# Start of the gate/up seven-product matmul: unit order of the first two weight groups, timing of the right-operand builds, and placement of the second norm's statistics

A Trainium2 kernel in Tile, reviewed for correctness before it was run.

## The reference

~~~python
import jax
import jax.numpy as jnp
from jax import lax
import numpy as np
D_MODEL = 2048
BATCH = 1
SEQ = 512
DEPTH = 1
CHUNK = 64
Q_BLOCK = 128
SB_HEAD_DIM = 64
SB_WIDTH = D_MODEL // 2
SB_HEADS = SB_WIDTH // SB_HEAD_DIM
CONV_GROUP_DIM = 64
CONV_WIDTH = D_MODEL // 4
CONV_GROUPS = CONV_WIDTH // CONV_GROUP_DIM
CONV_KERNEL = 31
SG_HEAD_DIM = 128
SG_WIDTH = D_MODEL // 4
SG_HEADS = SG_WIDTH // SG_HEAD_DIM
SG_CHUNK = 128
D_MIX = SB_WIDTH + CONV_WIDTH + SG_WIDTH
D_IN_PROJ = 3 * SB_WIDTH + 2 * CONV_WIDTH + 2 * SG_WIDTH
D_FF = ((8 * D_MODEL // 3 + 255) // 256) * 256
FFN_CONV_KERNEL = 3
EPS = 1e-6
kernel_name = 'hybrid_sb_conformer_sgmlp_block'
def rms_norm(x, g):
    xf = x.astype(jnp.float32)
    y = xf * lax.rsqrt(jnp.mean(xf * xf, axis=-1, keepdims=True) + EPS)
    return (y * g.astype(jnp.float32)).astype(x.dtype)
def head_rms_norm(x, n_heads, g):
    shp = x.shape
    y = rms_norm(x.reshape(shp[:-1] + (n_heads, shp[-1] // n_heads)), g.reshape(n_heads, -1))
    return y.reshape(shp)
def group_layer_norm(x, g, b, n_groups):
    shp = x.shape
    xf = x.astype(jnp.float32).reshape(shp[:-1] + (n_groups, shp[-1] // n_groups))
    mu = jnp.mean(xf, axis=-1, keepdims=True)
    var = jnp.mean(jnp.square(xf - mu), axis=-1, keepdims=True)
    y = ((xf - mu) * lax.rsqrt(var + EPS)).reshape(shp)
    return (y * g.astype(jnp.float32) + b.astype(jnp.float32)).astype(x.dtype)
def causal_depthwise_conv(x, w, b):
    k, c = w.shape
    y = lax.conv_general_dilated(
        x, w[:, None, :].astype(x.dtype), window_strides=(1,), padding=[(k - 1, 0)],
        dimension_numbers=('NWC', 'WIO', 'NWC'), feature_group_count=c)
    return y + b.astype(x.dtype)
def stick_breaking_attention(q, k, v):
    s_len, dh = q.shape[1], q.shape[3]
    scale = dh ** -0.5
    outs = []
    for blk in range(s_len // Q_BLOCK):
        q0 = blk * Q_BLOCK
        kend = q0 + Q_BLOCK
        qb = q[:, q0:kend].astype(jnp.float32)
        kb = k[:, :kend].astype(jnp.float32)
        vb = v[:, :kend]
        z = jnp.einsum('bqhd,bkhd->bhqk', qb, kb) * scale
        t_idx = q0 + jnp.arange(Q_BLOCK)[:, None]
        s_idx = jnp.arange(kend)[None, :]
        causal = s_idx < t_idx
        log_beta = jax.nn.log_sigmoid(z)
        log_1m_beta = jnp.where(causal, jax.nn.log_sigmoid(-z), 0.0)
        suffix = lax.cumsum(log_1m_beta, axis=3, reverse=True) - log_1m_beta
        w = jnp.where(causal, jnp.exp(log_beta + suffix), 0.0)
        outs.append(jnp.einsum('bhqk,bkhd->bqhd', w.astype(vb.dtype), vb))
    return jnp.concatenate(outs, axis=1)
def conformer_conv(glu_in, conv_w, conv_b, ln_g, ln_b):
    a, gate = glu_in[..., :CONV_WIDTH], glu_in[..., CONV_WIDTH:]
    h = a * jax.nn.sigmoid(gate)
    h = causal_depthwise_conv(h, conv_w, conv_b)
    h = group_layer_norm(h, ln_g, ln_b, CONV_GROUPS)
    return jax.nn.silu(h)
def chunked_spatial_gating(uv, v_norm, w_s, b_s):
    bsz, s_len, _ = uv.shape
    uv = jax.nn.gelu(uv)
    u, v = uv[..., :SG_WIDTH], uv[..., SG_WIDTH:]
    v = head_rms_norm(v, SG_HEADS, v_norm)
    v = v.reshape(bsz, s_len // SG_CHUNK, SG_CHUNK, SG_HEADS, SG_HEAD_DIM)
    pos_chunk = jnp.arange(SG_CHUNK) // CHUNK
    allowed = pos_chunk[None, :] <= pos_chunk[:, None]
    w = jnp.where(allowed[None], w_s, 0.0).astype(v.dtype)
    mixed = jnp.einsum('hij,bnjhc->bnihc', w, v) + b_s.T.astype(v.dtype)[:, :, None]
    return u * mixed.reshape(bsz, s_len, SG_WIDTH)
def setup_inputs(seed: int = 0) -> dict:
    key = jax.random.key(seed)
    ks = jax.random.split(key, 19)
    f32 = jnp.float32
    def nrm(k, shape, scale):
        return jax.random.normal(k, shape, f32) * scale
    def gain(k, shape):
        return 1.0 + 0.02 * jax.random.normal(k, shape, f32)
    return {
        'x': nrm(ks[0], (BATCH, SEQ, D_MODEL), 1.0),
        'mix_norm': gain(ks[1], (DEPTH, D_MODEL)),
        'w_in': nrm(ks[2], (DEPTH, D_MODEL, D_IN_PROJ), D_MODEL ** -0.5),
        'conv_w': nrm(ks[3], (DEPTH, CONV_KERNEL, CONV_WIDTH), CONV_KERNEL ** -0.5),
        'conv_b': nrm(ks[4], (DEPTH, CONV_WIDTH), 0.02),
        'conv_ln_g': gain(ks[5], (DEPTH, CONV_WIDTH)),
        'conv_ln_b': nrm(ks[6], (DEPTH, CONV_WIDTH), 0.02),
        'sg_v_norm': gain(ks[7], (DEPTH, SG_WIDTH)),
        'sg_w': nrm(ks[8], (DEPTH, SG_HEADS, SG_CHUNK, SG_CHUNK), SG_CHUNK ** -0.5),
        'sg_b': gain(ks[9], (DEPTH, SG_HEADS, SG_CHUNK)),
        'merge_norm': gain(ks[10], (DEPTH, D_MIX)),
        'w_out': nrm(ks[11], (DEPTH, D_MIX, D_MODEL), D_MIX ** -0.5),
        'ffn_norm': gain(ks[12], (DEPTH, D_MODEL)),
        'w_gate': nrm(ks[13], (DEPTH, D_MODEL, D_FF), D_MODEL ** -0.5),
        'w_up': nrm(ks[14], (DEPTH, D_MODEL, D_FF), D_MODEL ** -0.5),
        'ffn_conv_w': nrm(ks[15], (DEPTH, FFN_CONV_KERNEL, D_FF), FFN_CONV_KERNEL ** -0.5),
        'ffn_conv_b': nrm(ks[16], (DEPTH, D_FF), 0.02),
        'w_down': nrm(ks[17], (DEPTH, D_FF, D_MODEL), D_FF ** -0.5),
        'final_norm': gain(ks[18], (D_MODEL,)),
    }
def reference(x, mix_norm, w_in, conv_w, conv_b, conv_ln_g, conv_ln_b, sg_v_norm, sg_w, sg_b,
              merge_norm, w_out, ffn_norm, w_gate, w_up, ffn_conv_w, ffn_conv_b, w_down, final_norm):
    bsz, s_len, _ = x.shape
    o_k = SB_WIDTH
    o_v = 2 * SB_WIDTH
    o_cv = 3 * SB_WIDTH
    o_sg = o_cv + 2 * CONV_WIDTH
    for l in range(DEPTH):
        h = rms_norm(x, mix_norm[l])
        proj = jnp.einsum('bsd,de->bse', h, w_in[l])
        q = proj[..., :o_k].reshape(bsz, s_len, SB_HEADS, SB_HEAD_DIM)
        k = proj[..., o_k:o_v].reshape(bsz, s_len, SB_HEADS, SB_HEAD_DIM)
        v = proj[..., o_v:o_cv].reshape(bsz, s_len, SB_HEADS, SB_HEAD_DIM)
        y_sb = stick_breaking_attention(q, k, v).reshape(bsz, s_len, SB_WIDTH)
        y_cv = conformer_conv(proj[..., o_cv:o_sg], conv_w[l], conv_b[l], conv_ln_g[l], conv_ln_b[l])
        y_sg = chunked_spatial_gating(proj[..., o_sg:], sg_v_norm[l], sg_w[l], sg_b[l])
        g = merge_norm[l]
        y = jnp.concatenate([
            head_rms_norm(y_sb, SB_HEADS, g[:SB_WIDTH]),
            head_rms_norm(y_cv, CONV_GROUPS, g[SB_WIDTH:SB_WIDTH + CONV_WIDTH]),
            head_rms_norm(y_sg, SG_HEADS, g[SB_WIDTH + CONV_WIDTH:]),
        ], axis=-1)
        x = x + jnp.einsum('bse,ed->bsd', y, w_out[l])
        h = rms_norm(x, ffn_norm[l])
        gate = causal_depthwise_conv(jnp.einsum('bsd,df->bsf', h, w_gate[l]), ffn_conv_w[l], ffn_conv_b[l])
        up = jnp.einsum('bsd,df->bsf', h, w_up[l])
        x = x + jnp.einsum('bsf,fd->bsd', jax.nn.silu(gate) * up, w_down[l])
    return rms_norm(x, final_norm)
_first_inputs = setup_inputs
def setup_inputs(seed=0):
    import zlib
    import numpy as np
    out = dict(_first_inputs(seed))
    spreads = {}
    factors = {'mix_norm': 2.936,
     'conv_b': 3.645,
     'conv_ln_g': 6.354,
     'conv_ln_b': 7.063,
     'sg_v_norm': 8.0,
     'sg_b': 8.0,
     'merge_norm': 3.748,
     'ffn_norm': 5.073,
     'ffn_conv_b': 7.139,
     'final_norm': 2.843}
    for name, (base, spread) in spreads.items():
        noise = np.random.default_rng([zlib.crc32(name.encode()), seed]).standard_normal(out[name].shape)
        drawn = base * np.exp(spread * noise) if base else spread * noise
        out[name] = jnp.asarray(drawn.astype(out[name].dtype))
    for name, factor in factors.items():
        out[name] = (out[name] * factor).astype(out[name].dtype)
    return out
_narrow_inputs = setup_inputs
def setup_inputs(seed=0):
    out = dict(_narrow_inputs(seed))
    wider = {'conv_ln_g': 4.73, 'conv_ln_b': 4.08, 'sg_v_norm': 6.24, 'sg_b': 7.52, 'final_norm': 3.2}
    for name, times in wider.items():
        mean = out[name].mean()
        out[name] = (mean + times * (out[name] - mean)).astype(out[name].dtype)
    return out
_drawn_inputs = setup_inputs
def setup_inputs(seed=0):
    import zlib
    import numpy as np
    out = dict(_drawn_inputs(seed))
    spreads = {}
    factors = {}
    for name, (base, spread) in spreads.items():
        noise = np.random.default_rng([zlib.crc32(name.encode()), seed]).standard_normal(out[name].shape)
        drawn = base * np.exp(spread * noise) if base else spread * noise
        out[name] = jnp.asarray(drawn.astype(out[name].dtype))
    for name, factor in factors.items():
        out[name] = (out[name] * factor).astype(out[name].dtype)
    return out
~~~

## The kernel before

This version passed the check below.

Parts that the change does not touch are left out, as marked.

~~~python
import math
from contextlib import ExitStack
import concourse.bass as bass
import concourse.tile as tile
from concourse import mybir
from concourse.masks import make_identity
from concourse._compat import with_exitstack
F32 = mybir.dt.float32
F32R = mybir.dt.float32r
AF = mybir.ActivationFunctionType
ALU = mybir.AluOpType
P = 128
S = 512
D = 2048
KT = D // P
NT = S // P
DFF = 5632
NF = DFF // P
SBW = 1024
O_K, O_V, O_CV, O_SG = 1024, 2048, 3072, 4096
CVW = 512
SGW = 512
TAPS = 31
EPS = 1e-6
SLACK = 1.0
GELU_C = math.sqrt(2.0 / math.pi)
class Issue:
    RATE = {"scalar": (0.2, 0.00083), "vector": (0.12, 0.00104), "gpsimd": (0.15, 0.0012)}
    OPS = {
# ... lines 30 to 63 left out
    def need(self, cond):
        while not cond():
            t = min(self.tasks, key=lambda t: (t[0], t[1]))
            self.clock = max(self.clock, t[0])
# ... lines 68 to 94 left out
):
# ... lines 96 to 100 left out
    const = ctx.enter_context(tc.tile_pool(name="const", bufs=1))
    up_stage, mix_stage, gating_stage = ExitStack(), ExitStack(), ExitStack()
    act = up_stage.enter_context(tc.tile_pool(name="act", bufs=32))
    wp = mix_stage.enter_context(tc.tile_pool(name="wp", bufs=3))
    sb = gating_stage.enter_context(tc.tile_pool(name="sb", bufs=1))
    dram = ctx.enter_context(tc.tile_pool(name="dram", bufs=1, space=bass.MemoryType.DRAM))
    psum = ctx.enter_context(tc.tile_pool(name="psum", bufs=1, space=bass.MemoryType.PSUM))
    NS2K = 39
    def s2k(name, dt=F32):
        return sb.tile([P, S], dt, tag="s2k", bufs=NS2K, name=name)
    def mm(name):
        return psum.tile([P, S], F32, tag="mm", bufs=4, name=name)
    def zz(name):
        return psum.tile([P, S], F32, tag="zz", bufs=4, name=name)
    zfree = [4]
    def zget(name):
        while zfree[0] == 0:
            yield 0.3
        zfree[0] -= 1
        return zz(name)
    def zput():
        zfree[0] += 1
    def act_tile(name):
        return act.tile([P, S], F32R, tag="act", name=name)
# ... lines 125 to 137 left out
    ident = const.tile([P, P], F32, name="ident")
    make_identity(nc, ident)
    rows_m = const.tile([16, P], F32, name="rows_m")
    nc.scalar.dma_start(out=rows_m, in_=mix_norm[0].rearrange("(k p) -> k p", p=P))
    def columns(rows, n, name):
        ps = zz(f"ps_{name}")
        transpose(ps[:, 0:n], rows, ident[0:n, 0:n])
        t = const.tile([P, n], F32, name=name)
# ... lines 146 to 150 left out
    ones_f = const.tile([P, P], F32, name="ones_f")
    pool.memset(ones_f, 1.0)
    neghalf = const.tile([P, 1], F32, name="neghalf")
    pool.memset(neghalf, -0.5)
    eps_t = const.tile([P, 1], F32, name="eps_t")
# ... lines 156 to 158 left out
    SB_KT = list(range(8))
    OUT_ORDER = list(range(8, 12)) + SB_KT + list(range(12, 16))
# ... lines 161 to 170 left out
    NG = NF // 4
# ... lines 172 to 174 left out
    def w_load(i):
        if i < len(plan):
            src, k0, nk, c0, ncol = plan[i]
            raws[i] = wp.tile([P, nk, ncol], F32, tag="raw", bufs=3, name="w_raw")
# ... lines 179 to 181 left out
            )
    def split(hi, lo, src, hi_eng=None, lo_eng=None):
        if hi_eng is None:
            act_.copy(hi, src)
        else:
            hi_eng.tensor_copy(hi, src)
        return (lo_eng or vec).tensor_tensor(out=lo, in0=src, in1=hi.bitcast(F32), op=ALU.subtract)
    def w_split(j):
# ... lines 190 to 193 left out
        hi = wp.tile([P, nk, ncol], F32R, tag="whi", bufs=4, name="w_hi")
        lo = wp.tile([P, nk, ncol], F32R, tag="wlo", bufs=4, name="w_lo")
# ... lines 196 to 209 left out
    def mm3(o, lh, ll, rh, rl, first, last):
        matmul(o, lh, rh, first, False)
        matmul(o, lh, rl, False, False)
        return matmul(o, ll, rh, False, last)
    def proj_t(h, hook=None):
        banks = [mm("pt") for _ in range(2)]
        for kt in range(KT):
# ... lines 217 to 260 left out
    def rstd_cols(out_, in_, n):
        pool.tensor_scalar(out=out_, in0=in_, scalar1=1.0 / n, scalar2=EPS, op0=ALU.mult, op1=ALU.add)
        return pool.tensor_tensor(out=out_, in0=out_, in1=neghalf.to_broadcast(list(out_.shape)), op=ALU.pow)
    def rstd_wide(out_, ms):
        act_.activation(out_, ms, AF.Ln, bias=eps_t)
# ... lines 266 to 275 left out
    def token_stats(name, junk_tile):
        ssq = const.tile([P, NT, 4], F32, name=f"ssq_{name}")
        rs = const.tile([P, NT], F32, name=f"rstd_{name}")
# ... lines 279 to 287 left out
    def token_row(rs, name):
        ps = zz("ps_row")
        for tt in range(NT):
            dg = const.tile([P, P], F32, tag="diag", bufs=2, name="diag")
# ... lines 292 to 295 left out
        r = const.tile([P, S], F32, name=f"row_{name}")
# ... lines 297 to 319 left out
    rows_a = const.tile([48, P], F32, name="rows_a")
# ... lines 321 to 324 left out
    rows_c = const.tile([TAPS * 4, P], F32, name="rows_c")
    nc.sync.dma_start(out=rows_c, in_=conv_w[0].rearrange("k (c p) -> (k c) p", p=P))
    rows_f = [const.tile([2 * NF, P], F32, name=f"rows_f{i}") for i in range(2)]
# ... lines 328 to 330 left out
    sgb = const.tile([P, SGW], F32, name="sgb")
    nc.sync.dma_start(out=sgb, in_=sg_b[0].rearrange("h i -> (h i)").partition_broadcast(P))
    hT = load_transposed(xblk[0], 0, zz, 0)
    for j in range(3):
        w_split(j)
    def next_x(kt):
        if kt % 4 == 1 and kt < 12:
            hT.extend(load_transposed(xblk[kt // 4 + 1], kt // 4 + 1, zz, 0))
    cols_a, cols_c, cols_f = None, None, None
    def gains(kt):
        nonlocal cols_a, cols_c, cols_f
        if kt == 0:
            cols_a = columns(rows_a, 48, "cols_a")
            cols_c = columns(rows_c, TAPS * 4, "cols_c")
            cols_f = [columns(rows_f[i], 2 * NF, f"cols_f{i}") for i in range(2)]
    ones128 = const.tile([P, P], F32R, name="ones128")
# ... lines 347 to 351 left out
    ones64 = const.tile([P, P], F32R, name="ones64")
# ... lines 353 to 359 left out
    tri = const.tile([P, P], F32R, name="tri")
# ... lines 361 to 368 left out
    mask = const.tile([P, 3 * P], F32R, name="mask")
    pool_copy(mask, mask_f)
    ident_r = const.tile([P, P], F32R, name="ident_r")
    pool_copy(ident_r, ident)
    negones = const.tile([P, P], F32R, name="negones")
    pool.tensor_scalar(out=negones, in0=ones_f, scalar1=-1.0, scalar2=0.0, op0=ALU.mult, op1=ALU.add)
    rstd1, add1, fin1 = token_stats("x", lambda: s2k("junk"))
    row1 = [None]
    def stats_x():
        for tt in range(NT):
# ... lines 379 to 382 left out
        yield 2.0
        row1[0] = token_row(rstd1, "x")
    iss.spawn(stats_x())
    Yn = [None] * KT
    def col_sum(o, ones, t):
        hi, lo = s2k("cs_hi", F32R), s2k("cs_lo", F32R)
# ... lines 389 to 458 left out
    for half in range(2):
        banks = proj_t(hT, next_x if half == 0 else None)
        if half == 0:
            gains(0)
            iss.need(lambda: row1[0] is not None)
        a_sb, _ = by_row(banks, "cv_a")
        g_sb, w = by_row(proj_t(hT), "cv_g")
        iss.spawn(glu(a_sb, g_sb), w)
    def evac_v(banks):
        tiles = []
        for tt in range(NT):
            vf = sb.tile([P, 256], F32, tag="vf", bufs=2, name="vf")
            src = banks[tt // 2][:, (tt % 2) * 256 : (tt % 2) * 256 + 256]
            act_.activation(vf, src, AF.Copy, scale=rstd1[:, tt : tt + 1])
            v = sb.tile([P, 4, 2, 64], F32R, tag="v", bufs=8, name="v")
# ... lines 474 to 478 left out
    HALF = [(slice(0, 64), slice(64, 128)), (slice(64, 128), slice(0, 64))]
# ... lines 480 to 502 left out
    SEGS = {"C": ((3, 0, 256), (2, 256, 256)), "B": ((1, 0, 128),), "A": ((0, 0, 0),)}
    REAL = {"C": slice(128, 512), "B": slice(0, 384), "A": slice(0, 512)}
# ... lines 505 to 525 left out
    def bank_chain(hd, bank):
# ... lines 527 to 552 left out
        hd.sp[bank] = e
        if bank != "A":
            iss.spawn(add_later(hd, bank, e))
        yield 0.2
        wt = s2k("w")
        hd.exps += 1
        w = act_.activation(wt[:, real], z[:, real], AF.Exp)
        yield w
        zput()
        wh, wl = s2k("wt_hi", F32R), s2k("wt_lo", F32R)
        if bank == "C":
            pool.memset(wh[:, 0:P].bitcast(F32), 0.0)
            pool.memset(wl[:, 0:P].bitcast(F32), 0.0)
        yield split(wh[:, real], wl[:, real], wt[:, real], hi_eng=vec) + SLACK
        if bank == "C":
            hd.av = yield from zget("av")
        while hd.av is None:
            yield 0.3
        for pi, part in enumerate((wh, wl)):
            for n, (j, c, t0) in enumerate(segs):
                matmul(
                    hd.av[:, t0:S], hd.v[j][:, hd.h % 4].rearrange("p a d -> p (a d)"), part[:, c : c + S - t0],
                    bank == "C" and n == 0 and pi == 0, False,
                )
        hd.done += 1
    ypairs = {}
    def merge_av(hd):
        while hd.done < 3:
            yield 0.3
        if hd.h % 2 == 0:
            ypairs[hd.h // 2] = s2k("ypair")
        y = ypairs[hd.h // 2]
        a, b = HALF[hd.h % 2]
        yield 0.2
        yield act_.copy(y[a, :], hd.av[b, :])
        w = vec.tensor_tensor(out=y[a, :], in0=y[a, :], in1=hd.av[a, :], op=ALU.add)
        merged[0] += 1
        yield w
        zput()
        if hd.h % 2 == 1:
            yield from finish(hd.h // 2, y, ones64)
    def attention_worker():
        for h in range(16):
            while len(heads_in) <= h:
                yield 1.0
            started[0] += 1
            hd = Head()
            hd.h, (hd.q, hd.k, hd.v) = h, heads_in[h]
            hd.z, hd.sp, hd.exps, hd.done, hd.av, hd.summed = {}, {}, 0, 0, None, []
            for i, bank in enumerate("CBA"):
                iss.spawn(bank_chain(hd, bank), 1.4 * i)
            iss.spawn(merge_av(hd), 1.0)
            while hd.av is None:
                yield 0.3
    iss.spawn(attention_worker())
    for g in range(4):
        banks = proj_n(hT)
        iss.need(lambda: merged[0] >= 4 * (g - 1))
        v = evac_v(banks)
        banks = proj_t(hT)
        qf = [s2k("q_f") for _ in range(2)]
        for m in range(2):
            vec.scalar_tensor_tensor(
                out=qf[m], in0=banks[m], scalar=0.125, in1=row1[0], op0=ALU.mult, op1=ALU.mult
            )
        kf, w = by_row(proj_t(hT), "k_f")
        iss.spawn(stack_group(qf, kf, v), w)
    wst = const.tile([P, 4, P], F32, name="wst")
    wraw = s2k("wraw")
    nc.scalar.dma_start(out=wraw.rearrange("p (h j) -> p h j", h=4), in_=sg_w[0].rearrange("h i j -> i h j"))
    def gate_weights():
        yield 6.0
        ps = yield from zget("ps_ws")
        for h in range(4):
            transpose(ps[:, h * P : (h + 1) * P], wraw[:, h * P : (h + 1) * P], ident)
        yield 0.2
        w = vec.tensor_copy(wst, ps.rearrange("p (h i) -> p h i", h=4))
        yield w
        zput()
        pool.memset(wst[64:128, :, 0:64], 0.0)
    iss.spawn(gate_weights())
    mixed = [None] * 4
    def gate_v(half):
        st = sb.tile([P, NT, 2], F32, tag="sgst", bufs=2, name="sgst")
        for tt in range(NT):
            dst = vn[tt][:, 256 * half : 256 * half + 256]
            for i in range(2):
                junk = sb.tile([P, P], F32, tag="sgj", bufs=2, name="sgj")
                w = act_.activation(junk, dst[:, i * P : (i + 1) * P], AF.Square, accum_out=st[:, tt, i : i + 1])
        yield w
        yield rstd_cols(st, st, P)
        for tt in range(NT):
            for i in range(2):
                sl = vn[tt][:, (2 * half + i) * P : (2 * half + i + 1) * P]
                w = vec.tensor_scalar(out=sl, in0=sl, scalar1=st[:, tt, i : i + 1], scalar2=None, op0=ALU.mult)
            yield w
        for h in (2 * half, 2 * half + 1):
            mx = yield from zget("mixed")
            for n in range(NT):
                matmul(
                    mx[:, n * P : (n + 1) * P], vn[n][:, h * P : (h + 1) * P], wst[:, h, :], True, True, f32=True
                )
            yield 0.2
            Y = s2k("sg_y")
            w = vec.scalar_tensor_tensor(
                out=Y.rearrange("p (n i) -> p n i", n=NT), in0=mx.rearrange("p (n i) -> p n i", n=NT),
                scalar=gcol(60 + h), in1=sgb[:, None, h * P : (h + 1) * P].to_broadcast([P, NT, P]),
                op0=ALU.mult, op1=ALU.add,
            )
            yield w
            zput()
            mixed[h] = Y
    def gate_u(half, u):
        for i in range(2):
            h = 2 * half + i
            while mixed[h] is None:
                yield 0.3
            yield vec.tensor_tensor(out=mixed[h], in0=mixed[h], in1=u[i], op=ALU.mult)
            iss.spawn(finish(12 + h, mixed[h], ones128))
    vn = [s2k("sg_v") for _ in range(NT)]
    for half in range(2):
        banks = proj_n(hT)
        for tt in range(NT):
            dst = vn[tt][:, 256 * half : 256 * half + 256]
            src = banks[tt // 2][:, (tt % 2) * 256 : (tt % 2) * 256 + 256]
            w = act_.activation(dst, src, AF.Gelu_apprx_tanh, scale=rstd1[:, tt : tt + 1])
        exp_ln_table()
        iss.spawn(gate_v(half), w)
    yT = {}
    def out_operand(kt):
        iss.need(lambda: Yn[kt] is not None)
        hi, lo = act_tile("yT_hi"), act_tile("yT_lo")
        split(hi, lo, Yn[kt])
        yT[kt] = (hi, lo)
    def first_operands(kt):
        if kt in (4, 7, 10, 13):
            out_operand(OUT_ORDER[len(yT)])
    for half in range(2):
        u, _ = by_row(proj_t(hT, first_operands if half else None), "sg_u")
        for t in u:
            w = act_.activation(t, t, AF.Gelu_apprx_tanh)
        exp_ln_table()
        iss.spawn(gate_u(half, u), w)
    rstd2, add2, fin2 = token_stats("x1", lambda: tmp("junk"))
    x1 = [[None] * NT for _ in range(4)]
    x1_dram = [[dram.tile([P, S], F32, name=f"x1_{nb}_{tt}") for tt in range(NT)] for nb in range(4)]
    def right_pool(stage, name, **k):
        return stage.enter_context(tc.tile_pool(name=name, bufs=1, side="right", reuse_waits="tile", **k))
    x1_stage = ExitStack()
    def open_up_stage():
        nonlocal tmp_pool, raw_pool, x1_pool, act2
        gating_stage.close()
        tmp_pool = right_pool(up_stage, "tmp")
        raw_pool = right_pool(up_stage, "raw")
        act2 = right_pool(up_stage, "act2")
        x1_pool = right_pool(x1_stage, "x1")
    tmp_pool = raw_pool = x1_pool = act2 = None
    def tmp(name):
        return tmp_pool.tile([P, S], F32, tag="tmp", bufs=12, name=name)
    groups = [(w, 256 * fp) for fp in range(NF // 2) for w in (w_gate, w_up)]
    blk = {}
    def blk_load(g):
        if g < len(groups):
            src, c0 = groups[g]
            for h in range(2):
                for q in range(2):
                    t = raw_pool.tile([P, 4, 256], F32, tag="raw", bufs=6, name="b_raw")
                    k0 = (8 * h + 4 * q) * P
                    nc.sync.dma_start(
                        out=t, in_=src[k0 : k0 + 4 * P, c0 : c0 + 256].rearrange("(k p) c -> p k c", p=P)
                    )
                    blk[g, h, q] = t
    HT = S // 2
    R, fa, late = {}, {}, [0]
    def r_tile(name, first=False):
        if first:
            return act2.tile([P, S], F32R, tag="ra", bufs=16, name=name)
        late[0] += 1
        if late[0] <= 32:
            return act_tile(name)
        return act2b.tile([P, S], F32R, tag="rb", bufs=8, name=name)
    def turned(kt, tag_fn, name):
        ps = tag_fn("ps_tr")
        for tt in range(NT):
            transpose(ps[:, tt * P : (tt + 1) * P], x1[kt // 4][tt][:, (kt % 4) * P : (kt % 4 + 1) * P], ident)
        f = tmp(name)
        act_.activation(f, ps, AF.Copy, scale=gcol(32 + kt))
        return f
    def halves_of(t):
        return t[:, 0:HT], t[:, HT:S]
    def build_a(j, tag_fn):
        fa[j] = f = turned(j, tag_fn, "f_a")
        hi, lo = r_tile("ra_hi", True), r_tile("ra_lo", True)
        f0, f1 = halves_of(f)
        for at, name in enumerate(("R11", "T1")):
            if at:
                vec.tensor_tensor(out=f0, in0=f1, in1=f0, op=ALU.subtract)
            h, l = halves_of(hi)[at], halves_of(lo)[at]
            split(h, l, f0)
            R[name, j] = (h, l)
    def build_b(j, tag_fn):
        f, t = turned(j + 8, tag_fn, "f_b"), tmp("t_b")
        t1, r12 = halves_of(fa.pop(j))
        r21, r22 = halves_of(f)
        t2, t3 = halves_of(t)
        hi, lo = r_tile("rb_hi"), r_tile("rb_lo")
        split(hi, lo, f)
        R["R21", j], R["R22", j] = zip(halves_of(hi), halves_of(lo))
        pool.tensor_tensor(out=t3, in0=r22, in1=r12, op=ALU.subtract)
        vec.tensor_tensor(out=t2, in0=r22, in1=t1, op=ALU.subtract)
        hi, lo = r_tile("rc_hi"), r_tile("rc_lo")
        split(hi, lo, t)
        R["T2", j], R["T3", j] = zip(halves_of(hi), halves_of(lo))
        vec.tensor_tensor(out=r21, in0=r21, in1=t2, op=ALU.subtract)
        h, l = halves_of(r_tile("rd"))
        split(h, l, r21)
        R["T4", j] = (h, l)
    WHEN = {1: {3: 0, 6: 1, 9: 2, 12: 3}, 2: {3: 4, 6: 5, 9: 6, 12: 7}, 3: {6: 0, 9: 1, 12: 2, 14: 3}}
    for nb in range(4):
        tag_fn, other = (mm, zz) if nb % 2 == 0 else (zz, mm)
        banks = [tag_fn("po") for _ in range(NT)]
        for n, kt in enumerate(OUT_ORDER):
            if nb == 0 and n + 4 < KT:
                out_operand(OUT_ORDER[n + 4])
            rows_by_weight(banks, yT[kt], n == 0, n == KT - 1)
            if nb == 0 and n == KT - 5:
                open_up_stage()
            if n in WHEN.get(nb, ()):
                (build_b if nb == 3 else build_a)(WHEN[nb][n], other)
            if n == KT - 5:
                for tt in range(NT):
                    x1[nb][tt] = x1_pool.tile([P, S], F32, tag="x1", bufs=8, name="x1")
                    nc.sync.dma_start(out=x1[nb][tt], in_=x[tt * P : (tt + 1) * P, nb * S : (nb + 1) * S])
        for tt in range(NT):
            vec.tensor_tensor(out=x1[nb][tt], in0=x1[nb][tt], in1=banks[tt], op=ALU.add)
            add2(tt, nb, x1[nb][tt])
            nc.sync.dma_start(out=x1_dram[nb][tt], in_=x1[nb][tt])
        if nb == 2:
            blk_load(0)
    mix_stage.close()
    sp = up_stage.enter_context(tc.tile_pool(name="split", bufs=1, reuse_waits="tile"))
    SEQ = (
        ("L11", "R11"), ("S1", "T1"), ("L12", "R21"), ("S3", "T3"), ("S2", "T2"), ("S4", "R22"), ("L22", "T4"),
    )
    UNITS = [(g, i, q) for g in range(len(groups)) for i in range(7) for q in range(2)]
    sums, parts = {}, {}
    def raw_block(g, name, q):
        return blk[g, int(name[2]) - 1, q][:, :, (int(name[1]) - 1) * P : int(name[1]) * P]
    def operand(g, name, q):
        return raw_block(g, name, q) if name[0] == "L" else sums[g, name, q]
    SUMS = {
        "S1": ("L21", "L22", ALU.add), "S3": ("L11", "L21", ALU.subtract),
        "S2": ("S1", "L11", ALU.subtract), "S4": ("L12", "S2", ALU.subtract),
    }
    def make_sum(n):
        g, i, q = UNITS[n]
        name = SEQ[i][0]
        if name in SUMS:
            a, b, op = SUMS[name]
            if g == 1 and name == "S1":
                t = tmp("b_sum").rearrange("p (k c) -> p k c", k=4)
            else:
                t = sp.tile([P, 4, P], F32, tag="sum", bufs=5, name="b_sum")
            pool.tensor_tensor(out=t, in0=operand(g, a, q), in1=operand(g, b, q), op=op)
            sums[g, name, q] = t
    def make_split(n):
        g, i, q = UNITS[n]
        if i == 0 and q == 0 and g > 0:
            blk_load(g + 1)
        hi = sp.tile([P, 4, P], F32R, tag="bhi", bufs=5, name="b_hi")
        lo = sp.tile([P, 4, P], F32R, tag="blo", bufs=4, name="b_lo")
        src = operand(g, SEQ[i][0], q)
        if SEQ[i][0] in SUMS:
            hp = zz("b_hp").rearrange("p (k c) -> p k c", k=4)
            act_.copy(hi, src)
            act_.copy(hp.bitcast(F32R), src)
            vec.tensor_tensor(out=lo, in0=src, in1=hp, op=ALU.subtract)
        else:
            split(hi, lo, src)
        parts[n] = (hi, lo)
    def fcol(k, f):
        return cols_f[k // 2][:, (k % 2) * NF + f : (k % 2) * NF + f + 1]
    t_dram = [dram.tile([P, S], F32, name=f"t_{f}") for f in range(NF)]
    sil = {}
    def gate_out(f, c):
        vec.tensor_tensor(out=c, in0=c, in1=row2, op=ALU.mult)
        s = tmp("ff_c")
        yield
        act_.activation(s, c, AF.Identity, bias=fcol(3, f), scale=fcol(2, f))
        yield
        for k in (1, 0):
            sh = 2 - k
            vec.scalar_tensor_tensor(
                out=s[:, sh:S], in0=c[:, 0 : S - sh], scalar=fcol(k, f), in1=s[:, sh:S],
                op0=ALU.mult, op1=ALU.add,
            )
            yield
        yield
        act_.activation(s, s, AF.Silu)
        yield
        pool.tensor_tensor(out=s, in0=s, in1=row2, op=ALU.mult)
        sil[f] = s
    def up_out(f, c):
        yield
        pool.tensor_tensor(out=c, in0=c, in1=sil.pop(f), op=ALU.mult)
        nc.sync.dma_start(out=t_dram[f], in_=c)
    AHEAD, SUM_AHEAD = 4, 6
    banks_of, outs_of = {}, {}
    def product(n):
        g, i, q = UNITS[n]
        if g not in banks_of:
            b1, b2 = mm("pt"), mm("pt")
            banks_of[g] = (*halves_of(b1), *halves_of(b2))
            outs_of[g] = (tmp("ff_g0"), tmp("ff_g1"))
        X, Y, Z1, Z2 = banks_of[g]
        acc = (X, Z1, Y, Z2, X, Z1, Z2)[i]
        hi, lo = parts.pop(n)
        for kk in range(4):
            rh, rl = R[SEQ[i][1], 4 * q + kk]
            mm3(acc, hi[:, kk, :], lo[:, kk, :], rh, rl, i < 2 and q == 0 and kk == 0, q == 1 and kk == 3)
        if q == 0:
            return
        (c11, c12), (c21, c22) = (halves_of(c) for c in outs_of[g])
        f0 = 2 * (g // 2)
        out_fn = gate_out if g % 2 == 0 else up_out
        if i == 2:
            act_.copy(c11, X)
            vec.tensor_tensor(out=c11, in0=c11, in1=Y, op=ALU.add)
        elif i == 3:
            vec.tensor_copy(c22, Z1)
            vec.tensor_tensor(out=c22, in0=c22, in1=Z2, op=ALU.add)
        elif i == 4:
            u_of[g] = tmp("ff_u")[:, 0:HT]
            act_.copy(u_of[g], X)
            vec.tensor_tensor(out=c22, in0=c22, in1=u_of[g], op=ALU.add)
        elif i == 5:
            vec.tensor_tensor(out=c12, in0=u_of[g], in1=Z1, op=ALU.add)
            out_steps.append(out_fn(f0, outs_of[g][0]))
        elif i == 6:
            vec.tensor_tensor(out=c21, in0=u_of[g], in1=Z2, op=ALU.add)
            out_steps.append(out_fn(f0 + 1, outs_of[g][1]))
    u_of = {}
    out_steps = []
    def run_steps():
        for st in list(out_steps):
            if next(st, st) is st:
                out_steps.remove(st)
    order = list(range(len(UNITS)))
    order[:28] = [*range(0, 4), *range(14, 18), *range(4, 14), *range(18, 28)]
    for n in range(SUM_AHEAD):
        make_sum(order[n])
    blk_load(1)
    for n in range(AHEAD):
        make_split(order[n])
    for j in range(4, 8):
        build_b(j, zz)
        if j == 5:
            x1_stage.close()
            act2b = right_pool(up_stage, "act2b")
    for tt in range(NT):
        fin2(tt)
    row2 = token_row(rstd2, "x1")
    for n, u in enumerate(order):
        if n + SUM_AHEAD < len(order):
            make_sum(order[n + SUM_AHEAD])
        if n + AHEAD < len(order):
            make_split(order[n + AHEAD])
        product(u)
        run_steps()
    while out_steps:
        run_steps()
    up_stage.close()
    d_stage = ctx.enter_context(ExitStack())
    dp = d_stage.enter_context(tc.tile_pool(name="down", bufs=1, reuse_waits="tile"))
    dplan = [(f, nb) for kg in range(4) for nb in range(4) for f in range(10 * kg, 10 * kg + 10, 2)]
    dplan += [(f, nb) for nb in range(4) for f in (40, 42)]
    n_steps = 2 * 16 * 5
    raw_d, halves_d, t_parts = {}, {}, {}
    def dn_load(i):
        if i < len(dplan):
            f, nb = dplan[i]
            raw_d[i] = dp.tile([P, 2, S], F32, tag="raw", bufs=4, name="w_raw")
            nc.sync.dma_start(
                out=raw_d[i],
                in_=w_down[f * P : (f + 2) * P, nb * S : (nb + 1) * S].rearrange("(k p) c -> p k c", p=P),
            )
    def big(name):
        return dp.tile([P, S], F32R, tag="big", bufs=52, name=name)
    def dn_split(j):
        i, s = divmod(j, 2)
        if i >= len(dplan):
            return
        if j < n_steps:
            hi = dp.tile([P, S], F32R, tag="whi", bufs=4, name="w_hi")
            lo = dp.tile([P, S], F32R, tag="wlo", bufs=4, name="w_lo")
        else:
            hi, lo = big("w_hi"), big("w_lo")
        split(hi, lo, raw_d[i][:, s, :])
        halves_d[j] = (hi, lo)
        if s == 1:
            del raw_d[i]
            dn_load(i + 4)
    t_raw = {}
    def t_load(f):
        if f < NF:
            t_raw[f] = dp.tile([P, S], F32, tag="t_raw", bufs=4, name="t_raw")
            nc.sync.dma_start(out=t_raw[f], in_=t_dram[f])
    def t_split(f):
        if f < NF:
            hi, lo = big("t_hi"), big("t_lo")
            split(hi, lo, t_raw.pop(f))
            t_parts[f] = (hi, lo)
            t_load(f + 4)
    for f in range(4):
        t_load(f)
        dn_load(f)
    t_next = 0
    for _ in range(4):
        t_split(t_next)
        t_next += 1
    for j in range(3):
        dn_split(j)
    x1 = [[dp.tile([P, S], F32, name=f"x2_{nb}_{tt}") for tt in range(NT)] for nb in range(4)]
    j = 0
    n_last = n_steps
    for kg in range(4):
        for nb in range(4):
            banks = [(mm if nb % 2 else zz)("pd") for _ in range(NT)]
            if kg == 0:
                for tt in range(NT):
                    nc.sync.dma_start(out=x1[nb][tt], in_=x1_dram[nb][tt])
            for f in range(10 * kg, 10 * kg + 10):
                if t_next < min(NF, 10 * kg + 24) and (t_next < 10 * kg + 10 or j % 2 == 0):
                    t_split(t_next)
                    t_next += 1
                if j + 3 < n_steps:
                    dn_split(j + 3)
                elif n_last < 2 * len(dplan):
                    dn_split(n_last)
                    n_last += 1
                hi, lo = halves_d.pop(j)
                j += 1
                for tt in range(NT):
                    ts_ = slice(tt * P, (tt + 1) * P)
                    th, tl = t_parts[f]
                    mm3(banks[tt], th[:, ts_], tl[:, ts_], hi, lo, f == 10 * kg, f == 10 * kg + 9)
            for tt in range(NT):
                vec.tensor_tensor(out=x1[nb][tt], in0=x1[nb][tt], in1=banks[tt], op=ALU.add)
    gain = [dp.tile([P, S], F32, name=f"gain{nb}") for nb in range(4)]
    for nb in range(4):
        nc.sync.dma_start(out=gain[nb], in_=final_norm[nb * S : (nb + 1) * S].partition_broadcast(P))
    rstd3, add3, _ = token_stats("o", lambda: dp.tile([P, S], F32, tag="junk", bufs=2, name="junk"))
    ms3 = const.tile([P, NT, 4], F32, name="ms3")
    for tt in range(NT):
        ts_ = slice(tt * P, (tt + 1) * P)
        for nb in range(4):
            bank = mm("pl") if tt % 2 == 0 else zz("pl")
            for f in range(4):
                while n_last <= min(n_steps + 4 * nb + f + 3, n_steps + 15):
                    dn_split(n_last)
                    n_last += 1
                hi, lo = halves_d[n_steps + 4 * nb + f]
                th, tl = t_parts[NF - 4 + f]
                mm3(bank, th[:, ts_], tl[:, ts_], hi, lo, f == 0, f == 3)
            o = x1[nb][tt]
            vec.tensor_tensor(out=o, in0=o, in1=bank, op=ALU.add)
            ss = add3(tt, nb, o)
            pool.tensor_scalar(
                out=ms3[:, tt, nb : nb + 1], in0=ss, scalar1=1.0 / D,
                scalar2=ms3[:, tt, nb - 1 : nb] if nb else EPS, op0=ALU.mult, op1=ALU.add,
            )
            vec.tensor_tensor(out=o, in0=o, in1=gain[nb], op=ALU.mult)
        r = rstd3[:, tt : tt + 1]
        pool.tensor_tensor(out=r, in0=ms3[:, tt, 3:4], in1=neghalf, op=ALU.pow)
        for nb in range(4):
            o = x1[nb][tt]
            if nb % 2 == 0:
                vec.tensor_scalar(out=o, in0=o, scalar1=r, scalar2=None, op0=ALU.mult)
            else:
                act_.activation(o, o, AF.Copy, scale=r)
            nc.sync.dma_start(out=out[ts_, nb * S : (nb + 1) * S], in_=o)
_INS = ['x', 'mix_norm', 'w_in', 'conv_w', 'conv_b', 'conv_ln_g', 'conv_ln_b', 'sg_v_norm', 'sg_w', 'sg_b',
        'merge_norm', 'w_out', 'ffn_norm', 'w_gate', 'w_up', 'ffn_conv_w', 'ffn_conv_b', 'w_down', 'final_norm']
_OUTS = [((1, 512, 2048), 'float32')]
def kernel(**inputs):
    import numpy as _np
    import concourse.bacc as _bacc
    import concourse.tile as _tile
    from concourse import mybir as _mybir
    from concourse.bass_utils import run_bass_kernel_spmd as _run
    nc = _bacc.Bacc("TRN2", target_bir_lowering=False, num_devices=1)
    arrays, args = {}, []
    for name in _INS:
        a = _np.ascontiguousarray(inputs[name])
        arrays[f"in_{name}_dram"] = a
        args.append(nc.dram_tensor(f"in_{name}_dram", a.shape, _mybir.dt.from_np(a.dtype), kind="ExternalInput").ap())
    for i, (shape, dtype) in enumerate(_OUTS):
        dt = _mybir.dt.from_np(_np.dtype(dtype))
        args.append(nc.dram_tensor(f"out_{i}_dram", shape, dt, kind="ExternalOutput").ap())
    with _tile.TileContext(nc) as tc:
        trunk_kernel(tc, *args)
    r = _run(nc, [arrays], core_ids=[0])
    got = tuple(r.results[0][f"out_{i}_dram"] for i in range(len(_OUTS)))
    return got[0]
~~~

## The change

The change shortens the stall between the output projection and the gate/up products. Only the right-hand operands of the first K half-block are needed at first, so `build_b(5)` to `build_b(7)`, the last column block's sums of squares and `row2` move into the product loop through `more_rows`. The first 28 units are reordered so that four q=0 units of groups 0 and 1 (4, 6, 18, 20) run while the remaining operands are built. The builds in the last output block start earlier, and the `ff_g0`/`ff_g1` tiles are taken only when first needed.

~~~diff
--- before.py
+++ after.py
@@ -749,10 +749,12 @@
                 vec.tensor_tensor(out=f0, in0=f1, in1=f0, op=ALU.subtract)
             h, l = halves_of(hi)[at], halves_of(lo)[at]
             split(h, l, f0)
             R[name, j] = (h, l)
-    def build_b(j, tag_fn):
-        f, t = turned(j + 8, tag_fn, "f_b"), tmp("t_b")
+    def build_b(j, tag_fn, f=None):
+        if f is None:
+            f = turned(j + 8, tag_fn, "f_b")
+        t = tmp("t_b")
         t1, r12 = halves_of(fa.pop(j))
         r21, r22 = halves_of(f)
         t2, t3 = halves_of(t)
         hi, lo = r_tile("rb_hi"), r_tile("rb_lo")
@@ -766,9 +768,9 @@
         vec.tensor_tensor(out=r21, in0=r21, in1=t2, op=ALU.subtract)
         h, l = halves_of(r_tile("rd"))
         split(h, l, r21)
         R["T4", j] = (h, l)
-    WHEN = {1: {3: 0, 6: 1, 9: 2, 12: 3}, 2: {3: 4, 6: 5, 9: 6, 12: 7}, 3: {6: 0, 9: 1, 12: 2, 14: 3}}
+    WHEN = {1: {3: 0, 6: 1, 9: 2, 12: 3}, 2: {3: 4, 6: 5, 9: 6, 12: 7}, 3: {2: 0, 5: 1, 8: 2, 11: 3}}
     for nb in range(4):
         tag_fn, other = (mm, zz) if nb % 2 == 0 else (zz, mm)
         banks = [tag_fn("po") for _ in range(NT)]
         for n, kt in enumerate(OUT_ORDER):
@@ -784,9 +786,10 @@
                     x1[nb][tt] = x1_pool.tile([P, S], F32, tag="x1", bufs=8, name="x1")
                     nc.sync.dma_start(out=x1[nb][tt], in_=x[tt * P : (tt + 1) * P, nb * S : (nb + 1) * S])
         for tt in range(NT):
             vec.tensor_tensor(out=x1[nb][tt], in0=x1[nb][tt], in1=banks[tt], op=ALU.add)
-            add2(tt, nb, x1[nb][tt])
+            if nb < 3:
+                add2(tt, nb, x1[nb][tt])
             nc.sync.dma_start(out=x1_dram[nb][tt], in_=x1[nb][tt])
         if nb == 2:
             blk_load(0)
     mix_stage.close()
@@ -862,17 +865,20 @@
         g, i, q = UNITS[n]
         if g not in banks_of:
             b1, b2 = mm("pt"), mm("pt")
             banks_of[g] = (*halves_of(b1), *halves_of(b2))
-            outs_of[g] = (tmp("ff_g0"), tmp("ff_g1"))
         X, Y, Z1, Z2 = banks_of[g]
         acc = (X, Z1, Y, Z2, X, Z1, Z2)[i]
         hi, lo = parts.pop(n)
         for kk in range(4):
             rh, rl = R[SEQ[i][1], 4 * q + kk]
             mm3(acc, hi[:, kk, :], lo[:, kk, :], rh, rl, i < 2 and q == 0 and kk == 0, q == 1 and kk == 3)
         if q == 0:
             return
+        if i < 2:
+            return
+        if g not in outs_of:
+            outs_of[g] = (tmp("ff_g0"), tmp("ff_g1"))
         (c11, c12), (c21, c22) = (halves_of(c) for c in outs_of[g])
         f0 = 2 * (g // 2)
         out_fn = gate_out if g % 2 == 0 else up_out
         if i == 2:
@@ -897,28 +903,45 @@
         for st in list(out_steps):
             if next(st, st) is st:
                 out_steps.remove(st)
     order = list(range(len(UNITS)))
-    order[:28] = [*range(0, 4), *range(14, 18), *range(4, 14), *range(18, 28)]
+    order[:28] = [
+        *range(0, 4), *range(14, 18), 4, 6, 18, 20, 5, *range(7, 14), 19, *range(21, 28),
+    ]
+    assert sorted(order[:28]) == list(range(28))
     for n in range(SUM_AHEAD):
         make_sum(order[n])
     blk_load(1)
     for n in range(AHEAD):
         make_split(order[n])
-    for j in range(4, 8):
-        build_b(j, zz)
-        if j == 5:
+    build_b(4, zz)
+    act2b = row2 = None
+    f_late = {}
+    def more_rows(n):
+        nonlocal act2b, row2
+        if n == 0:
+            build_b(5, zz)
+            for j in (6, 7):
+                f_late[j] = turned(j + 8, zz, "f_b")
+        elif n == 1:
+            for tt in range(NT):
+                add2(tt, 3, x1[3][tt])
             x1_stage.close()
             act2b = right_pool(up_stage, "act2b")
-    for tt in range(NT):
-        fin2(tt)
-    row2 = token_row(rstd2, "x1")
+            build_b(6, zz, f_late[6])
+        elif n == 3:
+            build_b(7, zz, f_late[7])
+        elif n == 6:
+            for tt in range(NT):
+                fin2(tt)
+            row2 = token_row(rstd2, "x1")
     for n, u in enumerate(order):
         if n + SUM_AHEAD < len(order):
             make_sum(order[n + SUM_AHEAD])
         if n + AHEAD < len(order):
             make_split(order[n + AHEAD])
         product(u)
+        more_rows(n)
         run_steps()
     while out_steps:
         run_steps()
     up_stage.close()
~~~

## The check

The check is the build for the chip, then a run in the instruction-level simulator with its race detector on. The run must end, and the outputs must be finite and agree with the reference within bounds. The ways it can end:

A. it passes
B. a data race: two accesses to the same memory (SBUF, PSUM or DRAM) that nothing orders, a PSUM bank conflict among them
C. a semaphore race: a wait that different increments can meet, or an increment or clear that is not ordered with a wait and can change what the wait sees
D. deadlock or hang: instructions wait on each other for ever, whether the build finds the cycle, the simulator stops, or the run times out
E. NaN or inf turns up in an output or on the way
F. wrong values: finite, but they differ from the reference by more than the check allows
G. a read of memory that was never written or still holds another tile's data, or an access out of bounds
H. the build refuses the kernel: no space, an operand or instruction that the hardware rules do not allow, or a check of the builder such as low-precision accumulation
I. the chip stops the program with an error

## The review, before the run

**Order of products against operands: safe.** Positions 0–7 use only R11 and T1, which `build_a` makes. Positions 8–11 (units 4, 6, 18, 20) are q=0 and need j=0..3, built in nb=3. Position 12 (unit 5) is the first to need j=4..7, and `build_b(7)` is traced at n=3.

**PSUM accumulation: safe.** Units 4 and 6 open Y and Z2 in different banks, and 18 and 20 use group 1's banks. X's and Z1's first matmuls cleared those banks earlier. Units 5 and 7 close the groups before the `i == 2` and `i == 3` reads, and units 8 and 10 add to X and Z1 only later.

**act and act2b: safe.** Each `build_b` takes five tiles. With WHEN at 2, 5, 8, 11, the released yT tiles number 6, 12, 18, 24 against 5, 10, 15, 20 needed. Tile 33 falls in `build_b(6)`, after `act2b` opens.

**x1 and row2: safe.** Every x1 reader is traced before `x1_stage.close()` at n=1. `row2` is set at n=6, before any `gate_out` step. The `nonlocal` names are bound beforehand.

**Raw weights.** Tag "raw" has `bufs=6`, and `blk_load(0)` plus `blk_load(1)` ask for 8 tiles. The seventh, `blk[1,1,0]`, needs a group-0 tile released.
- `blk[0,0,q]` is read last by `"S2": ("S1", "L11", ...)`.
- `blk[0,1,q]` is held longer, by S4 and the L22 split.
- So `blk[1,1,0]` cannot load before S2 of group 0, q=0 has been computed.

Unit 16 at position 6 is S1 of group 1, which reads L22 from `blk[1,1,0]`. It too must wait for that S2. This is why `if g == 1 and name == "S1"` puts its result in tmp: it then does not hold up the "sum" tag.

**Sums: the place that deserves the least trust.** Tag "sum" has `bufs=5`, and its tiles are first written in code order.
- Old order: S1q0, S1q1, S3q0, S3q1, S2q0, all of group 0. S2q0 is the fifth tile and needs no release, so raw blocks come free and group 1 proceeds.
- New order: units 2, 3, 6, **20**, 7, 8. S3 of group 1 (unit 20) now precedes S2q0, which becomes the sixth tile.

The sixth tile needs one of these five released:
- S1q0 is read by S2q0 itself.
- S1q1 is read by S2q1, which comes after S2q0 in the tag.
- S3 g0 q0 is released after its split at position 9.
- S3 g1 q0 is released after its split at position 11.
- S3 g0 q1 is released after its split at position 13.

Each of those splits writes a `b_hi` tile (tag "bhi"), and these are also first written in code order. Position 6 (unit 16) comes before 9, 11 and 13. Its `act_.copy(hi, src)` waits for S1 of group 1, hence for `blk[1,1,0]`, hence for S2q0.

The cycle is: S2q0 → "sum" slot → split at 9 → "bhi" order → split at 6 → S1 of group 1 → raw slot → S2q0. Reordering ready work cannot break it, because every edge is a data dependence, a slot release or same-tag order. `SUM_AHEAD` and `AHEAD` do not change the tag order.

**tmp adds a second chain.** `b_sum` of unit 16 is traced at n=0, before `build_b(5)`. The f tiles of j=5, 6, 7 therefore queue behind the same blocked write, and their zz banks stay held too. The old code traced those builds first.

**Numerics.** The same products are summed, and only the interleaving across banks changes. No new uninitialised read was found.

The scheduler should find no free slot while building and report the deadlock.

Chances: A 6, B 1, C 1, D 88, E 0.5, F 1, G 1, H 1, I 0.5.

Forecast: D.

## The result

The version deadlocked.

~~~text
DeadlockException: Deadlock detected!
Tile b_raw_7777 (needed by I-7778, InstDMACopy from kernel.py::721) is waiting for a slot of tag 'raw' of pool 'raw' (bufs=6); all of that tag's slots are held by b_raw_7353, b_raw_7355, b_raw_7357, b_raw_7359, b_raw_7773, b_raw_7775.
Tile b_sum_8090 (needed by I-8091, InstTensorTensor from kernel.py::83) is waiting for a slot of tag 'sum' of pool 'split' (bufs=5); all of that tag's slots are held by b_sum_7769, b_sum_7771, b_sum_7950, b_sum_8003, b_sum_8070.
If the tiles on a line above must be live at the same time, raise bufs= for their tag or give some of them another tag.
  line 1075, in kernel: with _tile.TileContext(nc) as tc:
~~~

## The repair

A later version passed the same check. Against the failing version:

~~~diff
--- before.py
+++ after.py
@@ -692,26 +692,25 @@
         for t in u:
             w = act_.activation(t, t, AF.Gelu_apprx_tanh)
         exp_ln_table()
         iss.spawn(gate_u(half, u), w)
     rstd2, add2, fin2 = token_stats("x1", lambda: tmp("junk"))
     x1 = [[None] * NT for _ in range(4)]
     x1_dram = [[dram.tile([P, S], F32, name=f"x1_{nb}_{tt}") for tt in range(NT)] for nb in range(4)]
     def right_pool(stage, name, **k):
         return stage.enter_context(tc.tile_pool(name=name, bufs=1, side="right", reuse_waits="tile", **k))
-    x1_stage = ExitStack()
     def open_up_stage():
         nonlocal tmp_pool, raw_pool, x1_pool, act2
         gating_stage.close()
         tmp_pool = right_pool(up_stage, "tmp")
         raw_pool = right_pool(up_stage, "raw")
         act2 = right_pool(up_stage, "act2")
-        x1_pool = right_pool(x1_stage, "x1")
+        x1_pool = right_pool(up_stage, "x1")
     tmp_pool = raw_pool = x1_pool = act2 = None
     def tmp(name):
         return tmp_pool.tile([P, S], F32, tag="tmp", bufs=12, name=name)
     groups = [(w, 256 * fp) for fp in range(NF // 2) for w in (w_gate, w_up)]
     blk = {}
     def blk_load(g):
         if g < len(groups):
             src, c0 = groups[g]
             for h in range(2):
@@ -724,19 +723,19 @@
                     blk[g, h, q] = t
     HT = S // 2
     R, fa, late = {}, {}, [0]
     def r_tile(name, first=False):
         if first:
             return act2.tile([P, S], F32R, tag="ra", bufs=16, name=name)
         late[0] += 1
         if late[0] <= 32:
             return act_tile(name)
-        return act2b.tile([P, S], F32R, tag="rb", bufs=8, name=name)
+        return x1_pool.tile([P, S], F32R, tag="x1", bufs=8, name=name)
     def turned(kt, tag_fn, name):
         ps = tag_fn("ps_tr")
         for tt in range(NT):
             transpose(ps[:, tt * P : (tt + 1) * P], x1[kt // 4][tt][:, (kt % 4) * P : (kt % 4 + 1) * P], ident)
         f = tmp(name)
         act_.activation(f, ps, AF.Copy, scale=gcol(32 + kt))
         return f
     def halves_of(t):
         return t[:, 0:HT], t[:, HT:S]
@@ -744,22 +743,20 @@
         fa[j] = f = turned(j, tag_fn, "f_a")
         hi, lo = r_tile("ra_hi", True), r_tile("ra_lo", True)
         f0, f1 = halves_of(f)
         for at, name in enumerate(("R11", "T1")):
             if at:
                 vec.tensor_tensor(out=f0, in0=f1, in1=f0, op=ALU.subtract)
             h, l = halves_of(hi)[at], halves_of(lo)[at]
             split(h, l, f0)
             R[name, j] = (h, l)
-    def build_b(j, tag_fn, f=None):
-        if f is None:
-            f = turned(j + 8, tag_fn, "f_b")
-        t = tmp("t_b")
+    def build_b(j, tag_fn):
+        f, t = turned(j + 8, tag_fn, "f_b"), tmp("t_b")
         t1, r12 = halves_of(fa.pop(j))
         r21, r22 = halves_of(f)
         t2, t3 = halves_of(t)
         hi, lo = r_tile("rb_hi"), r_tile("rb_lo")
         split(hi, lo, f)
         R["R21", j], R["R22", j] = zip(halves_of(hi), halves_of(lo))
         pool.tensor_tensor(out=t3, in0=r22, in1=r12, op=ALU.subtract)
         vec.tensor_tensor(out=t2, in0=r22, in1=t1, op=ALU.subtract)
         hi, lo = r_tile("rc_hi"), r_tile("rc_lo")
@@ -899,43 +896,37 @@
             out_steps.append(out_fn(f0 + 1, outs_of[g][1]))
     u_of = {}
     out_steps = []
     def run_steps():
         for st in list(out_steps):
             if next(st, st) is st:
                 out_steps.remove(st)
     order = list(range(len(UNITS)))
     order[:28] = [
-        *range(0, 4), *range(14, 18), 4, 6, 18, 20, 5, *range(7, 14), 19, *range(21, 28),
+        *range(0, 4), *range(14, 18), *range(4, 14), *range(18, 28)
     ]
     assert sorted(order[:28]) == list(range(28))
     for n in range(SUM_AHEAD):
         make_sum(order[n])
     blk_load(1)
     for n in range(AHEAD):
         make_split(order[n])
     build_b(4, zz)
-    act2b = row2 = None
-    f_late = {}
+    build_b(5, zz)
+    row2 = None
     def more_rows(n):
-        nonlocal act2b, row2
+        nonlocal row2
         if n == 0:
-            build_b(5, zz)
-            for j in (6, 7):
-                f_late[j] = turned(j + 8, zz, "f_b")
+            build_b(6, zz)
         elif n == 1:
             for tt in range(NT):
                 add2(tt, 3, x1[3][tt])
-            x1_stage.close()
-            act2b = right_pool(up_stage, "act2b")
-            build_b(6, zz, f_late[6])
-        elif n == 3:
-            build_b(7, zz, f_late[7])
+            build_b(7, zz)
         elif n == 6:
             for tt in range(NT):
                 fin2(tt)
             row2 = token_row(rstd2, "x1")
     for n, u in enumerate(order):
         if n + SUM_AHEAD < len(order):
             make_sum(order[n + SUM_AHEAD])
         if n + AHEAD < len(order):
             make_split(order[n + AHEAD])
~~~

## Which parts matter

Each of these was run through the same check:

- only the part of the repair at lines 708 to 708 (from `x1_pool = right_pool(x1_stage, "x1")`) of the failing version: was refused by the build ("ValueError: Not enough space for pool "act2b" with 16 kb per partition, max_allocated=0 in MemoryType.SB. There was 1.5 kb per partition left /   Pool allocated at kernel.py:700 /   line 1076, in kernel: trunk_kernel(tc, *args)")
- only the part of the repair at lines 733 to 733 (from `return act2b.tile([P, S], F32R, tag="rb", bufs=8, name=name)`) of the failing version: was refused by the build ("AssertionError: assertion failed: !self.released /   line 943, in trunk_kernel: more_rows(n) /   line 930, in more_rows: build_b(6, zz, f_late[6])")
- only the part of the repair at lines 908 to 908 (from `*range(0, 4), *range(14, 18), 4, 6, 18, 20, 5, *range(7, 14), 19, *ran`) of the failing version: passed the check

## Why

**The fault.** The fault is the new order list, `*range(0, 4), *range(14, 18), 4, 6, 18, 20, 5, *range(7, 14), 19, *range(21, 28)`. A unit is n = 14g + 2i + q, so unit 20 is S3 of group 1, q=0. It now stands before unit 8, which is S2 of group 0, q=0.

**Which tiles the message names.** `blk_load(0)` makes four raw tiles: 7353, 7355, 7357 and 7359. The first six `make_sum` calls cover units 0, 1, 2, 3, 14 and 15, and only units 2 and 3 are sums. They make 7769 and 7771, S1 of group 0. `blk_load(1)` follows, so 7777 is its third tile, `blk[1,1,0]`.

The "sum" tiles after that, in code order, are:
- unit 6: 7950
- unit 20: 8003
- unit 7: 8070
- unit 8: 8090

Units 16 and 17 go to tmp through `if g == 1 and name == "S1"`.

**First wait: 7777 on a raw slot.** All its holders come earlier in code. The earliest holder to come free is `blk[0,0,0]`. Its last reader is S2 q=0, `"S2": ("S1", "L11", ALU.subtract)`, the instruction that writes 8090, much later in code. Every other holder is released by later work that is itself blocked.

**Second wait: 8090 on one of five "sum" slots.** All five holders come earlier in code.
- 7769 is read by the very instruction that writes 8090.
- 7771 is read by S2 q=1, whose tile follows 8090 in the tag.
- 7950, 8003 and 8070 are released by their splits, at positions 9, 11 and 13 of the order.

**Closing the cycle.** The split at position 6 (unit 16) precedes those three splits in code, and tiles of tag "bhi" are first written in code order. That split copies S1 of group 1, which reads L22 from `blk[1,1,0]`, tile 7777. So 7777 waits for 8090, 8090 for the S3 splits, those for the split at position 6, and that split for 7777.

**Why the old order passes.** There the "sum" tiles are units 2, 3, 6, 7 and 8. S2 q=0 is the fifth and needs no release. Once written, it frees `blk[0,0,0]` for 7777. It also frees S1 q=0, already split, and S2 q=1 takes that slot. S2 q=1 then frees `blk[0,0,1]` for the last raw tile of group 1.

**What the repair does.** Restoring `*range(4, 14), *range(18, 28)` is the cure. The run with only that line passed, and it removes the cycle itself.

That run kept the failing version's `more_rows`, `f_late`, `WHEN`, delayed `add2` and late `ff_g0`/`ff_g1`, so none of these is at fault by itself.

The same run shows that the other lines of the repair are not needed to end the deadlock. They keep `x1_pool` open in `up_stage`, reuse its slots in place of `act2b`, and trace `build_b(5)` to `build_b(7)` earlier. Taken alone, line 708 left no space for `act2b`, and line 733 drew on a released pool. By the code, line 733 needs the pool that line 708 keeps open, and line 708 needs the 16 KiB of `act2b` not to be taken. That group without the order line was not run.

**Not settled.** The message prints only the raw and sum waits. The link through "bhi" comes from the first-write rule and the code. Raising "sum" to `bufs=6`, or moving only unit 20 behind unit 9 (S2 q=1), would break the cycle by the same count (not run). Directly behind unit 8, unit 20 would take the slot that S2 q=1 needs, and `blk[1,1,1]` would wait in the same way through the split at position 7. A sixth 2 KiB slot would not fit: the refusal of the run with only line 708 printed 1.5 kb per partition left, with the same pools open as here while `x1_pool` is open beside "split".

## On a chip

The build stops before any program exists, so nothing reaches the chip and no run shows harm there. Part of the cycle is the builder's own first-write order per tag. The Trainium skill's "Debugging Trainium Hangs" names an unsatisfiable set of dependencies as a cause of kernel hangs, which is what a program forced into this order would be (not run).

## The review in hindsight

The review was right in letter and cause. The deciding step was listing the "sum" tag in code order ("units 2, 3, 6, **20**, 7, 8"), seeing S2 q=0 move from fifth to sixth of five slots, and naming the releaser of each of the five holders. Following those splits back to position 6 and to `blk[1,1,0]` gave both tiles that the tool printed.

One passage could be read as naming a second cause: "**tmp adds a second chain.**" The builds for j=5, 6 and 7 do queue behind the blocked `b_sum`, but nothing in the cycle needs their results. S2 q=0 reads only S1 and a raw block, and the products up to position 11 use no operand that `build_b` makes for j=4..7. The run with only the order restored passed with those builds still traced after that `b_sum`, so this queue alone does not deadlock.

## What to carry to other kernels

When a change reorders work over tiles with a fixed number of slots, write out the first-write order of each tag again. For each tile beyond `bufs`, name the instruction that releases each holder. Check whether any such release waits, through another tag's order or a load, for the tile being allocated. One tile moved forward can be enough: here S2 q=0 went from fifth to sixth of five slots, and restoring that order alone passed.
